# A change to a kernel

A Trainium2 kernel in raw Bass. Each change is traced through the code before it is run; then its result is given, and at the end why.

## The inputs

From the reference program:

~~~python
D_MODEL = 1024
BATCH = 1
SEQ = 512
DEPTH = 1
CHUNK = 64
N_PREV_CHUNKS = 8
BAND = (N_PREV_CHUNKS + 1) * CHUNK
HEAD_DIM = 64
H_A = 8
H_B = 4
V_DIM_B = 2 * HEAD_DIM
W_A = H_A * HEAD_DIM
QK_B = H_B * 2 * HEAD_DIM
W_B = H_B * V_DIM_B
REL_CLIP = 128
N_REL = 2 * REL_CLIP + 1
ROT_DIM = HEAD_DIM // 4
ROPE_THETA = 500000.0
D_FF = 4 * D_MODEL
Q_BLOCK = 128
LN_EPS = 1e-5
RMS_EPS = 1e-5
NEG_INF = -1e30
DEEPNORM_ALPHA = (2.0 * DEPTH) ** 0.25
DEEPNORM_BETA = (8.0 * DEPTH) ** -0.25
N_GATES = 2
IN_COLS = 3 * W_A + 2 * QK_B + W_B + N_GATES * D_MODEL
GDN_HEADS = 4
GDN_HEAD_DIM = 128
GDN_WIDTH = GDN_HEADS * GDN_HEAD_DIM
GDN_CONV = 4
GDN_CHUNK = 64
DIL_HEADS = 8
DIL_HEAD_DIM = 64
DIL_WIDTH = DIL_HEADS * DIL_HEAD_DIM
DIL_PATTERNS = ((128, 1), (512, 4), (2048, 16))
BAND_BLOCK = 128
MIX_WIDTH = GDN_WIDTH + DIL_WIDTH
IN_COLS_2 = 3 * GDN_WIDTH + GDN_WIDTH + 2 * GDN_HEADS + 3 * DIL_WIDTH
D_FF_2 = 2816
FFN_CONV = 3
EPS = 1e-6
_drawn_inputs = setup_inputs
def setup_inputs(seed=0):
    out = dict(first_inputs(seed))
    for name, value in second_inputs(seed + 1).items():
        if name != "x":
            out[name + "_2"] = value
    return out
def setup_inputs(seed=0):
    import zlib
    import numpy as np
    out = dict(_drawn_inputs(seed))
    spreads = {}
    factors = {'b_gate': 5.35,
     'rel_bias': 2.824,
     'lambda_q1': 64.0,
     'lambda_q2': 3.346,
     'lambda_k2': 5.142,
     'subln_g': 3.553,
     'norm1_w_2': 3.73,
     'gdn_norm_w_2': 6.157,
     'norm2_w_2': 10.81,
     'final_norm_w_2': 8.017}
    for name, (base, spread) in spreads.items():
        noise = np.random.default_rng([zlib.crc32(name.encode()), seed]).standard_normal(out[name].shape)
        drawn = base * np.exp(spread * noise) if base else spread * noise
        out[name] = __import__('jax').numpy.asarray(drawn.astype(out[name].dtype))
    for name, factor in factors.items():
        out[name] = (out[name] * factor).astype(out[name].dtype)
    return out
~~~

## The kernel

This version passes the check below. Parts that the changes do not touch are left out, as marked.

~~~python
import math
from contextlib import ExitStack
import numpy as np
import concourse.bass as bass
from concourse import mybir
F32 = mybir.dt.float32
F32R = mybir.dt.float32r
I32 = mybir.dt.int32
ALU = mybir.AluOpType
ACT = mybir.ActivationFunctionType
AX = mybir.AxisListType
S = 512
# ... lines 13 to 53 left out
    mult = ((dist >= 0) & (dist <= 128)).astype(np.float64)
# ... lines 55 to 61 left out
PANELS = [("w_in", i) for u in range(4) for i in (u, 4 + u, 8 + u)]
# ... lines 63 to 66 left out
def ff_order(total, group, ahead):
    seq, done, groups = [], 0, -(-total // group)
# ... lines 69 to 86 left out
PANELS += [qkv_2(11, j) for j in range(3)]
PANELS += [("w_in_2", i) for i in (12, 13, 14, 15)]
PANELS += [("w_o_2", i) for i in range(8)]
for _kind, _i in FF2:
    if _kind == "up":
        PANELS += [("w_up", _i), ("w_up", 22 + _i)]
# ... lines 93 to 98 stand in the diff
LOW_AT = 3
def steps_of(name):
    return {"w_down_end": 6}.get(name, 8)
def k_order(name):
    return (4, 5, 6, 7, 0, 1, 2, 3) if name == "w_o_2" else tuple(range(steps_of(name)))
# ... lines 104 to 108 left out
def order_of_work():
    work, side, later = [], [], []
    st = {"loads": 0, "splits": 0, "lows": 0, "taken": 0, "done": 0}
    def do(*item):
        work.append(item)
# ... lines 114 to 126 left out
    def ready_weights(upto):
        while st["splits"] < min(len(PANELS), upto) and st["splits"] - HL < st["done"]:
            while st["loads"] < min(len(PANELS), st["splits"] + RAW):
                load_weights()
            do("split", st["splits"])
            st["splits"] += 1
    def low_weights(upto=None):
# ... lines 134 to 139 stand in the diff
        ready_weights(n + HL)
        if st["lows"] <= n:
            low_weights()
        st["taken"] += 1
        return n
    def project(name, i, steps=0, flush_at=3, then=None, between=(), low_at=LOW_AT):
# ... lines 146 to 148 left out
        for p, k in enumerate(k_order(name)):
# ... lines 150 to 156 left out
                    do(*item)
            if p < many - 1:
# ... lines 159 to 168 stand in the diff
            do("panel", n)
        many = steps_of(names[0][0])
# ... lines 171 to 261 left out
    first = [take("w_in", i) for i in (0, 4, 8)]
# ... lines 263 to 291 left out
        later.append(lambda u=u: start(side, unit_a, u))
# ... lines 293 to 306 left out
        later.append(lambda u=u: start(side, unit_b, u))
# ... lines 308 to 320 left out
        for half in (range(4), range(4, 8)):
# ... lines 322 to 331 left out
    def residual(name, tag, sums):
        first = project_first([(name, i) for i in range(BEGUN)], 4)
# ... lines 334 to 337 left out
    def layer_norm(norm, high, low):
# ... lines 339 to 351 left out
        for i in range(8):
# ... lines 353 to 363 left out
            if norm == 1:
                do("sum", 2, i)
            if i == 4:
                ready_weights(st["taken"] + HL)
                low_weights()
# ... lines 369 to 378 stand in the diff
                do("down", n)
                if i == 3:
                    do("sum", 1, m)
# ... lines 382 to 490 left out
        later.append(lambda h=h: do("siluend", h))
# ... lines 492 to 494 left out
        for _ in range(7):
# ... lines 496 to 499 left out
        for _ in range(6):
# ... lines 501 to 526 left out
        later.append(lambda h=h: do("siluend", h))
# ... lines 528 to 534 left out
    first = project_first([("w_o_2", i) for i in range(BEGUN)], 0, (
# ... lines 536 to 553 left out
    for kind, i in FF2:
# ... lines 555 to 566 left out
        else:
            if started:
                taps3()
            if i == 2:
                flush()
                first = project_first([("w_down_end", m) for m in range(BEGUN)])
# ... lines 573 to 609 left out
def at(*item):
    return RANK[item]
# ... lines 612 to 654 left out
for _shared, _kinds in SHARED.items():
    _count = 0
    for _item in WORK:
# ... lines 658 to 664 stand in the diff
           "scan1": "C", "scan2": "C", "scano": "Q", "scan2odd": "Q", "gated": "T", "sums2": "S", "rowcopy": "X", "idle": "S"}
SECOND = {"decay2": ("kk", "kq"), "scan2": ("scan2odd",)}
PAIRED = ("inv0", "inva", "invb", "solve", "solvek")
def place_banks():
    rings, bank, before, holds = {"X": (5,), "Q": (7,), "U": (7,)}, {}, {}, {}
    turn = dict.fromkeys("PSTOXQUCDI", 0)
    def place(item):
        ring = RING_OF[item[0]]
        b = rings[ring][turn[ring] % len(rings[ring])]
        turn[ring] += 1
        bank[item] = b
        before[item] = holds.get(b)
# ... lines 677 to 728 left out
GATE_HOMES = (41, 42, 43, 44, 45, 46, 47, 32, 33, 34, 35, 20, 21, 37, 38, 39)
STRIP_B, COS, SIN, ANG, TURN = 36, 37, 38, 39, 40
# ... lines 731 to 736 stand in the diff
DEC, EG, LT, AT, GT = 32, 8, 24, 20, 32
STATE, UU, STRIP_D = 8, 10, 48
# ... lines 739 to 745 stand in the diff
for _name, _n in (("soft", 96), ("freq", 2), ("lam", 8), ("lt", 128), ("sub", 1), ("half", 16), ("warm", 1), ("ss", 32),
                  ("ln", 32), ("rms", 16), ("cw", 48), ("rn", 32), ("ba", 32), ("bet", 16), ("al", 16), ("e1", 16),
# ... lines 748 to 755 left out
    def wait_ge(self, sem, value):
        if value > self.seen.get(sem.name, 0):
            self.e.wait_ge(sem, value)
            self.seen[sem.name] = value
# ... lines 760 to 766 left out
def build(nc, a, out):
    ctx = ExitStack()
# ... lines 769 to 774 stand in the diff
            pass
        Xf = sb("Xf", [128, 12, 512])
        Wraw = sb("Wraw", [128, RAW, 1024])
        Whi = sb("Whi", [128, HL, 1024], F32R)
        Wlo = sb("Wlo", [128, HL, 1024], F32R)
# ... lines 780 to 784 left out
        SG = Signals(nc, ctx)
# ... lines 786 to 790 left out
        def F(i):
            return Fm[:, i, :] if i < XF else Xf[:, i - XF, :]
        def R(i):
# ... lines 794 to 799 stand in the diff
            return sm[:, SM[name] + first:SM[name] + first + n]
        def col(name, i=0):
# ... lines 802 to 814 left out
        def half(r):
# ... lines 816 to 824 left out
        XT, XN = slice(0, 256), slice(256, 512)
# ... lines 826 to 864 left out
        def parts_of(name, i, k):
# ... lines 866 to 872 left out
                return (SG["merged_hi"], at("merge", k)), (SG["merged_lo"], at("mergelow", k))
            if name == "w_ff1":
# ... lines 875 to 881 stand in the diff
                if k < 4:
# ... lines 883 to 886 left out
            j = (8 * (i // 8) if name == "w_down" else 16) + k
            return (SG["hid2_hi"], at("gated2", j)), (SG["hid2_lo"], at("gated2", j))
        def high_part(n, k):
# ... lines 890 to 895 stand in the diff
                for kind in ("plain", "ropein", "gate"):
# ... lines 897 to 900 left out
            if name == "w_o":
# ... lines 902 to 909 stand in the diff
                if i < 16:
                    return SG["zin"], at("silu", i - 12)
                return SG["scaled"], at("scaled", 8 + i % 4, (i - 16) // 4)
            if name == "w_o_2":
# ... lines 914 to 921 stand in the diff
            if j >= 6:
                w.wait_ge(SG["out_p"], j - 5)
            else:
                w.wait_ge(SG["out_v"], j + 1)
# ... lines 926 to 931 stand in the diff
                if PANELS[i[0]][0] == "w_down_end":
                    return [(SG["down2_b"], at("down2b", *i))]
                return [(SG["merge_b"], at("merge", PANELS[i[0]][1]))]
            if kind == "score":
                return [(SG["masked"], at(*item))]
            if kind == "babank":
# ... lines 938 to 999 left out
        def made(u, j):
# ... lines 1001 to 1019 left out
        def affined(norm, j):
            if norm == 0 or j % 2:
                return SG["affine"], at("affine", norm, j)
            return SG["affine_v"], at("affinev", norm, j)
# ... lines 1024 to 1063 left out
        def q_freed(w, u, j):
            if 4 <= u < 8 and j < 2:
                w.wait_ge(SG["scored"], at("score", u - 4, 7))
            if 2 <= u < 8 and j == 2:
                w.wait_ge(SG["vturned"], at("vturn", u - 2))
        def tensor_engine(e):
# ... lines 1070 to 1075 stand in the diff
                if BEFORE[item] is not None:
                    for s, v in let_go(BEFORE[item]):
                        w.wait_ge(s, v)
            for what, *i in WORK:
                if what == "mm":
                    n, k = i
                    name, j = PANELS[n]
                    w.wait_ge(SG["w_hi"], n + 1)
                    w.wait_ge(*low_part(n))
# ... lines 1085 to 1089 left out
                    for part in parts_of(name, j, k):
                        w.wait_ge(*part)
                    b = bank("panelb" if split else "panel", n)
                    hi, lo = (x[:, n % HL, 128 * k:128 * k + 128] for x in (Whi, Wlo))
                    b = b[:, tokens_of(name, j)]
                    xh, xl = (x[:, tokens_of(name, j)] for x in features(name, j, k))
                    order = k_order(name)
                    first = k == order[0] or (split and k == 4)
                    last = k == order[-1]
                    mm(b, lo, xh, first, False)
                    mm(b, hi, xl, False, False)
# ... lines 1101 to 1106 stand in the diff
                        bank_free("panelb", n)
                    hi, lo = (x[:, n % HL, 128 * k:128 * k + 128] for x in (Whi, Wlo))
                    xh, xl = (x[:, LATER] for x in features(*PANELS[n], k))
                    b = bank("panelb", n)[:, LATER]
                    mm(b, lo, xh, k == 0, False)
                    mm(b, hi, xl, False, False)
# ... lines 1113 to 1115 left out
                elif what == "mmhigh":
# ... lines 1117 to 1121 left out
                    high, _ = parts_of(name, j, k)
                    w.wait_ge(*high)
                    hi, lo = (x[:, n % HL, 128 * k:128 * k + 128] for x in (Whi, Wlo))
                    mm(bank("panel", n), hi, features(name, j, k)[0], k == 0, False)
                    w.wait_ge(*((SG["first_lo"], 1) if n == 0 and k < 4 else low_part(n)))
                    mm(bank("panel", n), lo, features(name, j, k)[0], False, False)
                elif what == "mmlow":
                    n, k = i
                    name, j = PANELS[n]
                    _, low = parts_of(name, j, k)
                    w.wait_ge(*low)
                    last = k == steps_of(name) - 1
                    m = mm(bank("panel", n), Whi[:, n % HL, 128 * k:128 * k + 128], features(name, j, k)[1], False, last)
                    if last:
                        m.then_inc(SG["panel"], 1)
                elif what == "vturn":
                    u, = i
                    w.wait_ge(*made(u, 2))
# ... lines 1140 to 1145 left out
                elif what == "score":
# ... lines 1147 to 1149 left out
                    w.wait_ge(*made(u, 0))
                    w.wait_ge(*made(u, 1))
# ... lines 1152 to 1418 left out
                elif what == "gated":
                    h, = i
                    w.wait_ge(*sig("rmsed_g", "rmsn", h))
                    bank_free("gated", h)
                    for _, s in tiles4():
                        m = tr(bank("gated", h)[:, s], F(VTM + h)[:, s])
                    m.then_inc(SG["gated_turned"], 1)
        def scalar_engine(e):
            w = Waits(e)
# ... lines 1428 to 1442 stand in the diff
                    e.dma_start(F(j), a["x"][128 * j:128 * j + 128, :]).then_inc(SG[f"x_landed{j}"], 16)
                elif what == "splitfirst":
                    w.wait_ge(SG["first_landed"], 16)
                    act(Whi[:, 0, 0:512], Wraw[:, 0, 0:512]).then_inc(SG["first_hi"], 1)
                elif what == "xsplit":
                    j, = i
                    w.wait_ge(SG[f"x_landed{j}"], 16)
                    act(R(2 * j), F(j)).then_inc(SG["x_hi"], 1)
# ... lines 1451 to 1462 left out
                elif what == "vturn":
                    u, = i
                    w.wait_ge(SG["vturned"], at("vturn", u))
                    if 4 <= u < 8:
                        w.wait_ge(SG["valued"], at("value", u - 4, 3))
                    if u == 8:
                        w.wait_ge(*sig("baturned", "baturn"))
                    act(F(HOMES[u][3]), bank("vturn", u)).then_inc(SG["vt"], 1)
# ... lines 1471 to 1476 left out
                elif what == "turn":
                    u, j = i
                    n = 128 * (j // 2 + 1)
                    w.wait_ge(SG["turned"], at("turn", u, j))
# ... lines 1481 to 1483 left out
                    act(F(pt_home(u, j))[:, 0:n], bank("turn", u, j)[:, 0:n]).then_inc(SG["pt"], 1)
# ... lines 1485 to 1513 left out
                elif what == "gate":
# ... lines 1515 to 1517 left out
                    w.wait_ge(*sig("half", "halfgate"))
                    if 7 <= j < 11:
                        w.wait_ge(SG["masked"], at("score", 3, 7))
                    if 11 <= j < 13:
                        w.wait_ge(SG["vturned"], at("vturn", 7))
                    if j >= 13:
                        w.wait_ge(SG["roped"], at("rope", panel_of(7, 1)))
                    act(F(GATE_HOMES[j]), b, ACT.Tanh, bias=small("half", j), scale=0.5).then_inc(SG["gate"], 1)
                elif what == "merge":
                    j, = i
                    w.wait_ge(SG["gates_added"], at("merge", j))
                    act(R(2 * j), F(GATE_HOMES[j])).then_inc(SG["merged_hi"], 1)
                elif what == "sum":
# ... lines 1531 to 1535 left out
                    if j == 0:
# ... lines 1537 to 1540 left out
                        act(F(SUM2), sum_src(tag, j), ACT.Square).then_inc(SG["sq"], 1)
                    else:
# ... lines 1543 to 1545 left out
                        cols = sum_cols(tag, j)
                        act(F(SQ + r % 3)[:, cols], sum_src(tag, j)[:, cols], ACT.Square).then_inc(SG["sq"], 1)
# ... lines 1548 to 1551 left out
                elif what == "affine":
# ... lines 1553 to 1555 left out
                    w.wait_ge(SG["y_hi" if norm == 0 else "x2_hi"], j + 1)
                    act(F(j), F(j), ACT.Identity, bias=col(b, j), scale=col(g, j)).then_inc(SG["affine"], 1)
                elif what == "splity":
# ... lines 1559 to 1574 stand in the diff
                    w.wait_ge(*sig("gains", "gains"))
                    act(R(2 * j), F(j), ACT.Identity, bias=small("gains", 8 + j), scale=small("gains", j)).then_inc(SG["x2_hi"], 1)
# ... lines 1577 to 1582 left out
                elif what == "rmsrows" and i[0] != 4:
                    t_, = i
                    of, cols = ("rowcopy", LATER) if t_ == 5 else ("rmsrows", slice(0, 512))
                    w.wait_ge(*sig(of, "rmsrows", t_))
                    act(F({2: R1, 3: R2, 5: R3}[t_])[:, cols], bank(of, t_)[:, cols]).then_inc(SG["a_norm"], 1)
# ... lines 1588 to 1598 left out
                elif what == "tokens2":
# ... lines 1600 to 1603 left out
                    if j < 8:
                        if j > 0:
                            w.wait_ge(SG["sq_rn"], 4 * j)
                        for t, s in tiles4():
                            act(F(27)[:, s], b[:, s], ACT.Square, accum_out=small("rn", 4 * j + t)).then_inc(SG["sq_rn"], 1)
# ... lines 1609 to 1671 left out
                elif what == "sqg":
# ... lines 1673 to 1676 left out
                    for p in range(2):
                        j = 2 * p + s % 2
                        b = (s // 2) % 4
                        act(F(JUNK_D)[:, 256 * (s % 2) + 128 * p:256 * (s % 2) + 128 * p + 128], F(VTM + j)[:, 128 * b:128 * b + 128],
                            ACT.Square, accum_out=small("ss", 8 + 4 * j + b)).then_inc(SG["sq_g"], 1)
# ... lines 1682 to 1691 left out
                elif what == "gated":
                    h, = i
                    if h % 2:
                        w.wait_ge(SG["gatedz"], at("gated", h))
                        for z in (h - 1, h):
                            act(R(gated_home(z)), F(Z[z])).then_inc(SG["gated_hi"], 1)
                elif what == "splitx3":
                    j, = i
                    w.wait_ge(SG["mixed2"], at("mixed2", NTH["w_o_2", j]))
                    act(R(2 * j), F(X2 + j), scale=col("n2", j)).then_inc(SG["x3_hi"], 1)
# ... lines 1702 to 1709 left out
                elif what == "gated2":
                    j, = i
                    g = RANK["conv3", j] - 1
                    w.wait_ge(SG["taps3"], 2 * (g + 1))
# ... lines 1714 to 1720 stand in the diff
                elif what == "final":
                    m, = i
                    w.wait_ge(SG["down2"], at("down2", NTH["w_down_end", m]))
                    x = F(X2 + m)[:, tokens_of("w_down_end", m)]
                    act(x, x, scale=col("nf", m)).then_inc(SG["final"], 1)
                elif what == "finalb":
                    m, = i
                    w.wait_ge(SG["down2_b"], at("down2b", NTH["w_down_end", m]))
                    x = F(X2 + m)[:, LATER]
                    act(x, x, scale=col("nf", m)).then_inc(SG["final_b"], 1)
        def vector_engine(e):
            w = Waits(e)
            steps = [0]
            def tt(o, x, y, op):
                return e.tensor_tensor(o, x, y, op)
            def ts(o, x, s1, op0, s2=None, op1=None):
                if op1 is None:
                    return e.tensor_scalar(o, x, s1, None, op0)
                return e.tensor_scalar(o, x, s1, s2, op0, op1)
            def stt(o, x, s, y, op0, op1):
                return e.scalar_tensor_tensor(out=o, in0=x, scalar=s, in1=y, op0=op0, op1=op1)
            def own(instruction):
                steps[0] += 1
# ... lines 1744 to 1755 stand in the diff
                elif what == "lowfirst":
                    w.wait_ge(SG["first_hi"], 1)
                    tt(Wlo[:, 0, 0:512], Wraw[:, 0, 0:512], Whi[:, 0, 0:512].bitcast(F32), ALU.subtract).then_inc(SG["first_lo"], 1)
                elif what == "xsplit":
                    j, = i
                    w.wait_ge(SG["x_hi"], at("xsplit", j))
                    tt(R(2 * j + 1), F(j), R(2 * j).bitcast(F32), ALU.subtract).then_inc(SG["x_lo"], 1)
# ... lines 1763 to 1824 left out
                    e.tensor_tensor_reduce(p, bank("score", u, j)[:, 0:n], strip[:, 512 - n:512], 1.0, LOW, ALU.add, ALU.max,
                                           mx).then_inc(SG["masked"], 1)
# ... lines 1827 to 1867 left out
                elif what == "feat":
                    u, = i
                    w.wait_ge(SG["feat_hi"], at("feat", u))
                    hi, lo = (x.rearrange("p (r n) -> p r n", n=4) for x in (R(16 + 2 * u), R(17 + 2 * u)))
# ... lines 1872 to 1898 left out
                elif what == "sum":
# ... lines 1900 to 1908 left out
                    if j == 7 and tag < 4:
                        w.wait_ge(SG["sq"], at("sum", tag, 7))
                        w.wait_ge(SG["sum2"], 6 * (tag + 1))
                        tt(F(SUM2), F(SUM2), F(SQ + sq_rank(tag, 7) % 3), ALU.add).then_inc(SG["sum2_last"], 1)
                elif what == "centre":
# ... lines 1914 to 1916 left out
                    w.wait_ge(SG["sq"], at("sum", norm, j))
                    w.wait_ge(*sig("means", "means", norm))
                    tt(F(j), F(j), bank("means", norm), ALU.subtract).then_inc(SG["centred"], 1)
# ... lines 1920 to 1926 left out
                elif what == "lnstat":
# ... lines 1928 to 1930 left out
                    stt(var, bank("lnstat", norm)[:, 0:4], 1e-5, var, ALU.add, ALU.subtract).then_inc(SG["v_norm"], 1)
# ... lines 1932 to 1944 left out
                elif what == "lowy":
                    j, = i
# ... lines 1947 to 1962 stand in the diff
                    b = panel(n)
# ... lines 1964 to 1969 stand in the diff
                        tt(F(m), F(m), b, ALU.add).then_inc(SG["down"], 1)
# ... lines 1971 to 1975 left out
                elif what == "lowx2":
                    j, = i
                    w.wait_ge(*affined(1, j))
                    w.wait_ge(SG["x2_hi"], at("splitx2", j))
                    stt(R(2 * j + 1), F(j), col("n1", j), R(2 * j).bitcast(F32), ALU.mult, ALU.subtract).then_inc(SG["x2_lo"], 1)
                elif what == "wba":
                    w.wait_ge(SG["cg"], 64)
                    b, n1 = F(WBA)[:, 0:256].rearrange("p (k f) -> p k f", k=8), par[:, PCOLS["n1"]:PCOLS["n1"] + 8]
                    tt(b, b, n1.unsqueeze(2).broadcast_to([128, 8, 32]), ALU.mult).then_inc(SG["v_small"], 1)
# ... lines 1985 to 1994 left out
                elif what == "baf":
                    w.wait_ge(SG["betas"], 2)
                    w.wait_ge(*sig("rows", "rmsrows", 2))
                    tt(F(BAF), bank("babank"), F(R1), ALU.mult).then_inc(SG["v_small"], 1)
                elif what == "baturn":
                    w.wait_ge(*sig("baturned", "baturn"))
                    e.tensor_copy(small("ba", 0, 32), bank("baturn")[:, 0:32]).then_inc(SG["v_small"], 1)
# ... lines 2002 to 2111 left out
                elif what == "invb":
# ... lines 2113 to 2117 left out
                    cols = slice(0, 512) if n < 5 else XT
# ... lines 2119 to 2221 left out
                elif what == "gated2":
                    j, = i
                    g = RANK["conv3", j] - 1
                    hi, lo = (R(s) for s in HID2[j % 9])
                    w.wait_ge(SG["hid2_hi"], at("gated2", j))
                    tt(lo, F(C3 + g % 6), hi.bitcast(F32), ALU.subtract).then_inc(SG["hid2_lo"], 1)
                elif what == "down2":
# ... lines 2229 to 2237 left out
                    cols = tokens_of(*PANELS[n])
# ... lines 2239 to 2246 left out
                elif what == "storea":
# ... lines 2248 to 2251 left out
                    tt(x, x, bank("rmsrows", 4)[:, EARLIER], ALU.mult).then_inc(SG["out_a"], 1)
                elif what == "store" and i[0] < 6:
# ... lines 2254 to 2259 left out
                    tt(x, x, bank("rmsrows", 5)[:, LATER], ALU.mult).then_inc(SG["out_v"], 1)
        def pool_engine(e):
            w = Waits(e)
            def tt(o, x, y, op):
                return e.tensor_tensor(o, x, y, op)
# ... lines 2265 to 2267 left out
            for what, *i in WORK:
# ... lines 2269 to 2281 left out
                elif what == "sum":
# ... lines 2283 to 2289 left out
                    if 0 < j < 7:
                        w.wait_ge(SG["sq"], at("sum", tag, j))
                        if j > 1:
# ... lines 2293 to 2298 stand in the diff
                    w.wait_ge(SG["cg"], 64)
                    tt(by_tile(decay_mask(h)), every_tile(cg(G_INC)[:, 0:64], 64), each_column(small("ngc", 4 * h, 4), 64),
                       ALU.add).then_inc(SG["decaymask"], 1)
                elif what == "lower":
# ... lines 2303 to 2307 left out
                    tt(by_tile(inverse(h)[:, XT]), every_tile(cg(G_ID)[:, 0:64], 64), by_tile(F(level_home(h, 0))[:, 0:256]),
                       ALU.subtract).then_inc(SG["xt_first"], 1)
# ... lines 2310 to 2336 left out
                elif what == "store" and i[0] >= 6:
# ... lines 2338 to 2341 left out
                    tt(x, x, F(R3)[:, LATER], ALU.mult).then_inc(SG["out_p"], 1)
        def sync_engine(e):
# ... lines 2344 to 2346 left out
            for what, *i in WORK:
                if what == "load":
                    n, = i
                    name, j = PANELS[n]
                    width = 128 * steps_of(name)
# ... lines 2352 to 2357 stand in the diff
                    else:
                        dma(SG[f"landed{n % RAW}"], Wraw[:, n % RAW, 0:width], a[name][j])
# ... lines 2360 to 2380 left out
                elif what == "strip":
                    u, = i
                    if u >= 2:
                        w.wait_ge(SG["masked"], at("score", u - 2, 7))
                    for m in range(2):
                        dma(SG[f"strip{2 * (u % 2) + m}"], F(32 + 2 * (u % 2) + m), a["relb"][2 * u + m])
                elif what == "subln":
# ... lines 2388 to 2393 stand in the diff
                    dma(SG["cg"], F(WBA)[:, 0:256], a["w_ba"])
                elif what == "splitx2":
                    j, = i
                    w.wait_ge(*affined(1, j))
# ... lines 2398 to 2418 left out
        def _(e):
            sync_engine(e)
        @block.scalar
        def _(e):
            scalar_engine(e)
        @block.vector
        def _(e):
            vector_engine(e)
        @block.gpsimd
        def _(e):
            pool_engine(e)
        @block.tensor
        def _(e):
# ... lines 2432 to 2481 left out
~~~

## The check

Each version is built for the chip and then run in the instruction-level simulator with its race detector on. The run must end, and the outputs must be finite and agree with the reference within bounds. A version can fail by a data race, a semaphore race, a deadlock, NaN or inf, wrong values, a read of memory that it has not written, or a refusal by the build. The simulator fills memory that was never written with NaN and refuses most reads of bytes that still belong to an earlier tile.

## Change 1, to the kernel above

~~~diff
--- before.py
+++ after.py
@@ -93,6 +93,16 @@
     else:
         PANELS += [("w_down" if _i < 2 else "w_down_end", 8 * (_i % 2 if _i < 2 else 0) + m) for m in range(8)]
 NTH = {p: n for n, p in enumerate(PANELS)}
+def doubled(n):
+    name, i = PANELS[n]
+    return name == "w_ff1" and 5 <= i < 31
+PAIRS = [n for n, (_, i) in enumerate(PANELS) if doubled(n) and i % 2 == 1]
+PAIR_NO = {n: r for r, n in enumerate(PAIRS)}
+def pair_of(n):
+    return n - 1 + PANELS[n][1] % 2 if doubled(n) else None
+PRODUCTS = (1, 5, 2, 6, 3, 4, 7)
+def product_end(n, p):
+    return 7 * PAIR_NO[n] + PRODUCTS.index(p) + 1
 RAW = 4
 HL = 4
 BEGUN = 3
@@ -134,6 +144,10 @@
         while st["lows"] < (st["splits"] if upto is None else min(upto, st["splits"])):
             do("low", st["lows"])
             st["lows"] += 1
+    def blocks_of(n, half):
+        do("blocks", n, half)
+        do("blocksplit", n, half)
+        do("blocklow", n, half)
     def take(name, i):
         n = st["taken"]
         assert PANELS[n] == (name, i), (PANELS[n], name, i)
@@ -159,10 +173,55 @@
                 run(side, steps * (p + 1) // many - steps * p // many)
             if p == low_at:
                 low_weights()
+                if n + 2 in PAIRS:
+                    blocks_of(n + 2, 0)
+                if n + 1 in PAIRS:
+                    blocks_of(n + 1, 1)
         if then is not None:
             do(*then)
         run(side, steps - steps * (many - 1) // many)
         return n
+    def seven_up(i, before):
+        n = st["taken"]
+        assert PANELS[n] == ("w_ff1", i) and n in PAIRS
+        ready_weights(n + 2)
+        low_weights(n + 2)
+        st["taken"] += 2
+        follows = n + 2 in PAIRS
+        for bank in ("total", "single", "fifth"):
+            do(bank, n)
+        do("product", n, 1)
+        do("copy", n, 1)
+        do("product", n, 5)
+        do("copy", n, 5)
+        before()
+        ready_weights(n + 3)
+        do("product", n, 2)
+        do("addup", n, 2)
+        low_weights(n + 3)
+        do("product", n, 6)
+        do("copy", n, 6)
+        ready_weights(n + 4)
+        if follows:
+            do("blocks", n + 2, 0)
+            do("blocks", n + 2, 1)
+            do("blocksplit", n + 2, 0)
+        do("product", n, 3)
+        do("addup", n, 3)
+        low_weights(n + 4)
+        if follows:
+            do("blocklow", n + 2, 0)
+        do("relu2", i)
+        do("product", n, 4)
+        do("copy", n, 4)
+        do("product", n, 7)
+        st["done"] = n + 2
+        do("addup", n, 7)
+        do("hidlow", i)
+        if follows:
+            do("blocksplit", n + 2, 1)
+            do("blocklow", n + 2, 1)
+        do("relu2", i + 1)
     def project_first(names, skew=0, between=(), lows=None, apart=False):
         ns = [take(*x) for x in names]
         for n in ns:
@@ -369,10 +428,25 @@
     residual("w_o", "mixed", 0)
     layer_norm(0, "splity", "lowy")
     first = project_first([("w_ff1", i) for i in range(3)], apart=True)
+    do("ring", "P", (3, 7, 1, 2, 4, 0))
+    waiting = []
+    def hidden_lows():
+        while waiting:
+            do("hidlow", waiting.pop())
     for kind, i in FF1:
-        if kind == "up":
+        if kind == "up" and doubled(NTH["w_ff1", i]):
+            if NTH["w_ff1", i] in PAIRS:
+                seven_up(i, hidden_lows)
+                waiting.append(i + 1)
+                if NTH["w_ff1", i] + 2 not in PAIRS:
+                    hidden_lows()
+        elif kind == "up":
             n = first[i] if i < 3 else project("w_ff1", i)
             do("relu2", i)
+            do("hidlow", i)
+            if i == 2:
+                for q in range(4):
+                    do("ysums", q)
         else:
             for m in range(8):
                 n = project("w_ff2", 8 * i + m)
@@ -658,7 +732,7 @@
         for _name in _kinds.get(_item, _kinds.get(_item[0], ())):
             _count += 1
             VALUES[(_name, *_item)] = _shared, _count
-RING_OF = {"panel": "P", "panelb": "P", "score": "S", "babank": "S", "baturn": "S", "vturn": "T", "turn": "T",
+RING_OF = {"total": "P", "single": "P", "fifth": "P", "panel": "P", "panelb": "P", "score": "S", "babank": "S", "baturn": "S", "vturn": "T", "turn": "T",
            "feat": "T", "obank": "O", "vtok": "O", "means": "O", "lnrows": "O", "rmsrows": "O",
            "lnmean": "S", "lnstat": "X", "rmsstat": "X", "tokens2": "U", "turnk": "U", "turnq": "U", "decay1": "D", "kk": "S",
            "kq": "T", "inv0": "D", "inva": "I", "invb": "I", "solve": "I", "solvek": "I",
@@ -731,6 +805,9 @@
 JUNK = 31
 SUM1, SUM2, SQ, SUM1_ALL = 22, 23, 24, 27
 RELU, SQUARE = 28, 31
+BLOCK_HI, BLOCK_LO, BLOCKS, Y_SUMS = 18, 35, 39, 35
+Y_PARTS = (8, 9, 10, 11, 12, 13, 14, 15, 16, 17, 43, 44, 45, 46, 47, 48)
+HID = [(2 * j, 2 * j + 1) for j in range(8)] + [(32, 33)]
 CG, WBA, R1 = 45, 44, 38
 KTM, VTM, QTM, GK, GQ = 0, 4, 8, 12, 16
 CU, CT, BAF = 20, 23, 28
@@ -739,7 +816,6 @@
 Z, ZZ, JUNK_D = (29, 30, 36, 37), (28, 39), 46
 X2 = 12
 U3, C3, R2, R3 = 24, 27, 39, 40
-HID = [(2 * j, 2 * j + 1) for j in range(8)] + [(32, 33)]
 HID2 = [(16 + 2 * j, 17 + 2 * j) for j in range(9)]
 SM = {}
 _at = 0
@@ -769,6 +845,8 @@
     with ctx:
         def sb(name, shape, dt=F32):
             return ctx.enter_context(nc.sbuf_tensor(name, shape, dt))
+        with nc.sbuf_tensor("Er", [128, 49, 512], F32R) as Er:
+            pass
         Fm = sb("Fm", [128, 49, 512])
         Rm = sb("Rm", [128, 22, 512], F32R)
         with nc.sbuf_tensor("Xr", [128, 12, 512], F32R) as Xr:
@@ -794,6 +872,39 @@
             return Rm[:, i, :] if i < 22 else Xr[:, i - 22, :]
         def G(i):
             return Xf[:, i, :]
+        EARLIER, LATER = slice(0, 256), slice(256, 512)
+        def y_part(q, n):
+            return Er[:, Y_PARTS[4 * q + 2 * n], :], Er[:, Y_PARTS[4 * q + 2 * n + 1], :]
+        def moving(q, p):
+            cols = EARLIER if p in (1, 2, 5, 6) else LATER
+            if p in (1, 2, 3):
+                j = q if p == 1 else q + 4
+                return R(16 + 2 * j)[:, cols], R(17 + 2 * j)[:, cols]
+            return tuple(x[:, cols] for x in y_part(q, 0 if p in (5, 7) else 1))
+        def moving_made(q, p):
+            if p in (1, 2, 3):
+                j = q if p == 1 else q + 4
+                return (SG["y_hi"], at("splity", j)), (SG["y_lo"], at("lowy", j))
+            made = 2 * q + (1 if p in (5, 7) else 2)
+            return (SG["y_sum_hi"], made), (SG["y_sum_lo"], made)
+        def two(ap):
+            return ap.rearrange("p n c -> p (n c)")
+        def combined(half):
+            i = 2 * half
+            return (two(Er[:, BLOCK_HI + i:BLOCK_HI + i + 2, :]), two(Er[:, BLOCK_LO + i:BLOCK_LO + i + 2, :]),
+                    two(Fm[:, BLOCKS + i:BLOCKS + i + 2, :]))
+        def stationary(n, p):
+            if p in (1, 2, 4):
+                slot, first = (n % HL, 0 if p == 1 else 512) if p < 3 else ((n + 1) % HL, 512)
+                return tuple(x[:, slot, first:first + 512] for x in (Whi, Wlo))
+            half, first = {5: (0, 0), 6: (0, 512), 3: (1, 0), 7: (1, 512)}[p]
+            return tuple(x[:, first:first + 512] for x in combined(half)[0:2])
+        def copied(n, p):
+            return SG["copied"], 4 * PAIR_NO[n] + (1, 5, 6, 4).index(p) + 1
+        def added(n, p):
+            return SG["added"], 3 * PAIR_NO[n] + (2, 3, 7).index(p) + 1
+        def loaded(n):
+            return SG[f"landed{n % RAW}"], 16 * (n // RAW + 1)
         def bank(*item):
             return banks[BANK[item]][:, :]
         def small(name, first=0, n=1):
@@ -875,7 +986,7 @@
                 return (SG["y_hi"], at("splity", k)), (SG["y_lo"], at("lowy", k))
             if name == "w_ff2":
                 j = 8 * (i // 8) + k
-                return (SG["hid_hi"], at("relu2", j)), (SG["hid_lo"], at("relu2", j))
+                return (SG["hid_hi"], at("relu2", j)), (SG["hid_lo"], at("hidlow", j))
             if name == "w_in_2":
                 return (SG["x2_hi"], at("splitx2", k)), (SG["x2_lo"], at("lowx2", k))
             if name == "w_o_2":
@@ -890,6 +1001,10 @@
             return (SG["first_hi"], 1) if n == 0 and k < 4 else (SG["w_hi"], n + 1)
         def low_part(n):
             return SG["w_lo"], at("low", n)
+        def finished(n):
+            if pair_of(n) is not None:
+                return SG["product"], product_end(pair_of(n), 2 if pair_of(n) == n else 4)
+            return SG["panel"], n + 1 - sum(2 for m in PAIRS if m < n)
         def emptied(n):
             name, i = PANELS[n]
             if name == "w_in":
@@ -902,8 +1017,6 @@
                 return SG["mixed"], at("mixed", n)
             if name == "w_ff1":
                 return SG["relu"], at("relu2", i)
-            if name == "w_ff2":
-                return SG["down"], at("down", n)
             if name == "w_in_2":
                 if i < 12:
                     return SG["convin"], at("convin", CONVS.index(i))
@@ -914,8 +1027,9 @@
                 return SG["mixed2"], at("mixed2", n)
             if name == "w_up":
                 return SG["conv3in"], at("conv3", i)
+            if name == "w_ff2":
+                return SG["down"], at("down", n)
             return SG["down2"], at("down2", n)
-        EARLIER, LATER = slice(0, 256), slice(256, 512)
         def tokens_of(name, j):
             return EARLIER if name == "w_down_end" and j >= 4 else slice(0, 512)
         def store(e, w, j):
@@ -926,6 +1040,12 @@
             e.dma_start(out[128 * j:128 * j + 128, LATER], F(X2 + j)[:, LATER]).then_inc(SG["stored_odd" if j % 2 else "stored"], 16)
         def let_go(item):
             kind, i = item[0], item[1:]
+            if kind == "total":
+                return [added(*i, 7)]
+            if kind == "single":
+                return [added(*i, 2), copied(*i, 4)]
+            if kind == "fifth":
+                return [added(*i, 3)]
             if kind == "panel":
                 return [emptied(*i)]
             if kind == "panelb":
@@ -1070,6 +1190,8 @@
             w = Waits(e)
             def mm(o, l, r, first=True, last=True):
                 return e.matmul(o, l, r, start=first, stop=last)
+            def add(o, l, r, first=False, last=False):
+                return e.matmul(o, l, r, start=first, stop=last, skip_group_check=True)
             def tr(o, x):
                 return e.transpose(o, x, ident)
             def bank_free(*item):
@@ -1101,6 +1223,32 @@
                     m = mm(b, hi, xh, False, last or (name == "w_ab" and k == 3))
                     if last:
                         m.then_inc(SG["panel"], 1)
+                elif what == "product":
+                    n, p = i
+                    r = PAIR_NO[n]
+                    if p in (1, 2, 4):
+                        of = n + 1 if p == 4 else n
+                        w.wait_ge(SG["w_hi"], of + 1)
+                        w.wait_ge(*low_part(of))
+                    else:
+                        w.wait_ge(SG["block_hi"], 2 * r + (1 if p > 4 and p < 7 else 2))
+                        w.wait_ge(SG["block_lo"], 2 * r + (1 if p > 4 and p < 7 else 2))
+                    if p in (1, 2, 5):
+                        bank_free({1: "total", 2: "single", 5: "fifth"}[p], n)
+                    elif p != 4:
+                        w.wait_ge(*copied(n, {6: 1, 3: 5, 7: 6}[p]))
+                    o = bank({1: "total", 6: "total", 7: "total", 2: "single", 4: "single", 5: "fifth", 3: "fifth"}[p], n)
+                    o = o[:, LATER if p == 4 else EARLIER]
+                    hi, lo = stationary(n, p)
+                    for k in range(4):
+                        for part in moving_made(k, p):
+                            w.wait_ge(*part)
+                        xh, xl = moving(k, p)
+                        s = slice(128 * k, 128 * k + 128)
+                        add(o, lo[:, s], xh, p in (1, 2, 5) and k == 0)
+                        add(o, hi[:, s], xl)
+                        m = add(o, hi[:, s], xh, False, k == 3)
+                    m.then_inc(SG["product"], 1)
                 elif what == "mmb":
                     n, k = i
                     if k == 0:
@@ -1428,15 +1576,15 @@
             def act(o, x, func=ACT.Copy, **kw):
                 return e.activation(o, x, func, **kw)
             def panel(n):
-                w.wait_ge(SG["panel"], n + 1)
+                w.wait_ge(*finished(n))
                 return bank("panel", n)
             for what, *i in WORK:
                 if what == "split":
                     n, = i
-                    part = slice(512 if n == 0 else 0, 128 * steps_of(PANELS[n][0]))
-                    w.wait_ge(SG[f"landed{n % RAW}"], 16 * (n // RAW + 1))
+                    part = slice(512 if n == 0 or pair_of(n) == n - 1 else 0, 128 * steps_of(PANELS[n][0]))
+                    w.wait_ge(*loaded(n))
                     if n >= HL:
-                        w.wait_ge(SG["panel"], n - HL + 1)
+                        w.wait_ge(*finished(n - HL))
                     act(Whi[:, n % HL, part], Wraw[:, n % RAW, part]).then_inc(SG["w_hi"], 1)
                 elif what == "loadx" and i[0] in (0, 1):
                     j, = i
@@ -1559,16 +1707,46 @@
                     j, = i
                     w.wait_ge(SG["normed"], at("normed", 0, j))
                     act(R(16 + 2 * j), F(j), ACT.Identity, bias=col("ln1_b", j), scale=col("ln1_g", j)).then_inc(SG["y_hi"], 1)
+                elif what == "blocksplit":
+                    n, half_ = i
+                    r = PAIR_NO[n]
+                    w.wait_ge(SG["blocks_p" if half_ else "blocks"], 2 * r + 2)
+                    if r > 0:
+                        w.wait_ge(SG["product"], product_end(PAIRS[r - 1], 7 if half_ else 6))
+                    hi, _, raw = combined(half_)
+                    act(hi, raw).then_inc(SG["block_hi"], 1)
+                elif what == "ysums":
+                    q, = i
+                    for n in range(2):
+                        w.wait_ge(SG["y_sums"], 4 * q + (2 if n == 0 else 4))
+                        act(y_part(q, n)[0], F(Y_SUMS + 2 * q + n)).then_inc(SG["y_sum_hi"], 1)
+                elif what == "copy":
+                    n, p = i
+                    j = PANELS[n][1] + (p in (4, 5))
+                    w.wait_ge(SG["product"], product_end(n, p))
+                    w.wait_ge(SG["squared"], j - 2)
+                    b = bank({1: "total", 6: "total", 5: "fifth", 4: "single"}[p], n)
+                    act(F(RELU + j % 3)[:, EARLIER if p in (1, 4) else LATER], b[:, LATER if p == 4 else EARLIER]).then_inc(SG["copied"], 1)
                 elif what == "relu2":
                     j, = i
-                    b = panel(NTH["w_ff1", j])
+                    n = NTH["w_ff1", j]
+                    f, g = F(RELU + j % 3), F(SQUARE + j % 3)
+                    if doubled(n):
+                        w.wait_ge(*added(pair_of(n), 3 if pair_of(n) == n else 7))
+                        act(f, f, ACT.Relu).then_inc(SG["relu"], 1)
+                    else:
+                        b = panel(n)
+                        if j >= 3:
+                            w.wait_ge(SG["squared"], j - 2)
+                        act(f, b, ACT.Relu).then_inc(SG["relu"], 1)
+                    w.wait_ge(SG["relu"], j + 1)
                     if j >= 3:
-                        w.wait_ge(SG["squared"], j - 2)
-                    act(F(RELU + j % 3), b, ACT.Relu).then_inc(SG["relu"], 1)
+                        w.wait_ge(SG["hid_lo"], j - 2)
+                    act(g, f, ACT.Square).then_inc(SG["squared"], 1)
                     w.wait_ge(SG["squared"], j + 1)
                     if j >= 9:
-                        w.wait_ge(SG["panel"], NTH["w_ff2", 8 * ((j - 9) // 8) + 7] + 1)
-                    act(R(HID[j % 9][0]), F(SQUARE + j % 3)).then_inc(SG["hid_hi"], 1)
+                        w.wait_ge(*finished(NTH["w_ff2", 8 * ((j - 9) // 8) + 7]))
+                    act(R(HID[j % 9][0]), g).then_inc(SG["hid_hi"], 1)
                 elif what == "splitx2":
                     j, = i
                     w.wait_ge(SG["normed"], at("normed", 1, j))
@@ -1714,7 +1892,7 @@
                     act(F(C3 + g % 6), F(C3 + g % 6), ACT.Silu).then_inc(SG["silu"], 1)
                     w.wait_ge(SG["hidden2"], at("gated2", j))
                     if j >= 9:
-                        w.wait_ge(SG["panel"], NTH["w_down", 8 * ((j - 9) // 8) + 7] + 1)
+                        w.wait_ge(*finished(NTH["w_down", 8 * ((j - 9) // 8) + 7]))
                     act(R(HID2[j % 9][0]), F(C3 + g % 6)).then_inc(SG["hid2_hi"], 1)
                 elif what == "store" and i[0] % 2:
                     store(e, w, *i)
@@ -1744,12 +1922,12 @@
                 instruction.then_inc(SG["v_step"], 1)
                 w.wait_ge(SG["v_step"], steps[0])
             def panel(n, item="panel"):
-                w.wait_ge(SG["panel"], n + 1)
+                w.wait_ge(*finished(n))
                 return bank(item, n)
             for what, *i in WORK:
                 if what == "low":
                     n, = i
-                    part = slice(512 if n == 0 else 0, 128 * steps_of(PANELS[n][0]))
+                    part = slice(512 if n == 0 or pair_of(n) == n - 1 else 0, 128 * steps_of(PANELS[n][0]))
                     w.wait_ge(SG["w_hi"], n + 1)
                     hi, lo = (x[:, n % HL, part] for x in (Whi, Wlo))
                     tt(lo, Wraw[:, n % RAW, part], hi.bitcast(F32), ALU.subtract).then_inc(SG["w_lo"], 1)
@@ -1947,16 +2125,51 @@
                     w.wait_ge(*affined(0, j))
                     w.wait_ge(SG["y_hi"], at("splity", j))
                     tt(R(17 + 2 * j), F(j), R(16 + 2 * j).bitcast(F32), ALU.subtract).then_inc(SG["y_lo"], 1)
-                elif what == "relu2":
-                    j, = i
-                    w.wait_ge(SG["relu"], at("relu2", j))
-                    if j >= 3:
-                        w.wait_ge(SG["hid_hi"], j - 2)
-                    f = F(SQUARE + j % 3)
-                    tt(f, F(RELU + j % 3), F(RELU + j % 3), ALU.mult).then_inc(SG["squared"], 1)
+                elif what == "blocks" and i[1] == 0:
+                    n, _ = i
+                    r = PAIR_NO[n]
+                    s1, s2 = F(BLOCKS), F(BLOCKS + 1)
+                    if r > 0:
+                        w.wait_ge(SG["block_lo"], 2 * r - 1)
+                        w.wait_ge(SG["blocks_p"], 2 * r)
+                    else:
+                        w.wait_ge(SG["y_sum_lo"], 8)
+                    w.wait_ge(*loaded(n))
+                    w.wait_ge(*loaded(n + 1))
+                    tt(s1, Wraw[:, (n + 1) % RAW, 0:512], Wraw[:, (n + 1) % RAW, 512:1024], ALU.add).then_inc(SG["blocks"], 1)
+                    w.wait_ge(SG["blocks"], 2 * r + 1)
+                    tt(s2, s1, Wraw[:, n % RAW, 0:512], ALU.subtract).then_inc(SG["blocks"], 1)
+                elif what == "blocklow":
+                    n, half_ = i
+                    w.wait_ge(SG["block_hi"], 2 * PAIR_NO[n] + half_ + 1)
+                    w.wait_ge(SG["y_sum_lo"], 8)
+                    hi, lo, raw = combined(half_)
+                    tt(lo, raw, hi.bitcast(F32), ALU.subtract).then_inc(SG["block_lo"], 1)
+                elif what == "ysums":
+                    q, = i
+                    for n in range(2):
+                        w.wait_ge(SG["y_sum_hi"], 2 * q + n + 1)
+                        hi, lo = y_part(q, n)
+                        tt(lo, F(Y_SUMS + 2 * q + n), hi.bitcast(F32), ALU.subtract).then_inc(SG["y_sum_lo"], 1)
+                elif what == "hidlow":
+                    j, = i
                     w.wait_ge(SG["hid_hi"], j + 1)
-                    hi, lo = (R(s) for s in HID[j % 9])
-                    tt(lo, f, hi.bitcast(F32), ALU.subtract).then_inc(SG["hid_lo"], 1)
+                    hi, lo = (R(t) for t in HID[j % 9])
+                    tt(lo, F(SQUARE + j % 3), hi.bitcast(F32), ALU.subtract).then_inc(SG["hid_lo"], 1)
+                elif what == "addup":
+                    n, p = i
+                    j = PANELS[n][1] + (p == 7)
+                    f = F(RELU + j % 3)
+                    w.wait_ge(SG["product"], product_end(n, p))
+                    w.wait_ge(*copied(n, {2: 1, 3: 6, 7: 4}[p]))
+                    if p == 7:
+                        x = f.rearrange("p (n c) -> p n c", n=2)
+                        b = bank("total", n)[:, EARLIER].unsqueeze(1).broadcast_to([128, 2, 256])
+                    elif p == 2:
+                        x, b = f[:, EARLIER], bank("single", n)[:, EARLIER]
+                    else:
+                        x, b = f[:, LATER], bank("fifth", n)[:, EARLIER]
+                    tt(x, x, b, ALU.add).then_inc(SG["added"], 1)
                 elif what == "down":
                     n, = i
                     g, m = PANELS[n][1] // 8, PANELS[n][1] % 8
@@ -1964,6 +2177,7 @@
                     if g == 0:
                         w.wait_ge(SG["y_hi"], m + 1)
                         w.wait_ge(SG["y_lo"], m + 1)
+                        w.wait_ge(SG["y_sums"], 16)
                         stt(F(m), F(m), ALPHA, b, ALU.mult, ALU.add).then_inc(SG["down"], 1)
                     else:
                         w.wait_ge(SG["down"], at("down", NTH["w_ff2", 8 * g - 8 + m]))
@@ -2293,6 +2507,28 @@
                             w.wait_ge(SG["sum2"], sum2_count(tag, j) - 1)
                         cols = sum_cols(tag, j)
                         tt(F(SUM2)[:, cols], F(SUM2)[:, cols], F(SQ + sq_rank(tag, j) % 3)[:, cols], ALU.add).then_inc(SG["sum2"], 1)
+                elif what == "ysums":
+                    q, = i
+                    f, b = F(q), F(q + 4)
+                    sums, more = F(Y_SUMS + 2 * q), F(Y_SUMS + 2 * q + 1)
+                    w.wait_ge(*affined(0, q + 4))
+                    tt(sums[:, EARLIER], f[:, LATER], f[:, EARLIER], ALU.subtract).then_inc(SG["y_sums"], 1)
+                    tt(sums[:, LATER], b[:, LATER], f[:, LATER], ALU.subtract).then_inc(SG["y_sums"], 1)
+                    w.wait_ge(SG["y_sums"], 4 * q + 1)
+                    tt(more[:, EARLIER], b[:, LATER], sums[:, EARLIER], ALU.subtract).then_inc(SG["y_sums"], 1)
+                    w.wait_ge(SG["y_sums"], 4 * q + 3)
+                    tt(more[:, LATER], b[:, EARLIER], more[:, EARLIER], ALU.subtract).then_inc(SG["y_sums"], 1)
+                elif what == "blocks" and i[1] == 1:
+                    n, _ = i
+                    r = PAIR_NO[n]
+                    s2, s4, s3 = (F(BLOCKS + j) for j in (1, 2, 3))
+                    if r > 0:
+                        w.wait_ge(SG["block_lo"], 2 * r)
+                    w.wait_ge(SG["blocks"], 2 * r + 2)
+                    w.wait_ge(*loaded(n))
+                    w.wait_ge(*loaded(n + 1))
+                    tt(s3, Wraw[:, n % RAW, 0:512], Wraw[:, (n + 1) % RAW, 0:512], ALU.subtract).then_inc(SG["blocks_p"], 1)
+                    tt(s4, Wraw[:, n % RAW, 512:1024], s2, ALU.subtract).then_inc(SG["blocks_p"], 1)
                 elif what == "decaymask":
                     h, = i
                     w.wait_ge(*sig("kend_arg", "gates2", 5))
@@ -2352,6 +2588,9 @@
                     if n >= RAW:
                         w.wait_ge(SG["w_hi"], n - RAW + 1)
                         w.wait_ge(*low_part(n - RAW))
+                        if pair_of(n - RAW) is not None:
+                            w.wait_ge(SG["blocks"], 2 * PAIR_NO[pair_of(n - RAW)] + 2)
+                            w.wait_ge(SG["blocks_p"], 2 * PAIR_NO[pair_of(n - RAW)] + 2)
                     if n == 0:
                         dma(SG["first_landed"], Wraw[:, 0, 0:512], a[name][j][:, 0:512])
                         dma(SG["landed0"], Wraw[:, 0, 512:width], a[name][j][:, 512:width])
@@ -2388,6 +2627,7 @@
                     dma(SG["strip_bd"], F(STRIP_B), a["strips"][:, 0:512])
                 elif what == "gdnconsts":
                     w.wait_ge(SG["gates_added"], at("merge", 7))
+                    w.wait_ge(SG["product"], product_end(PAIRS[-1], 7))
                     for t in range(3):
                         width = min(512, N_G * 128 - 512 * t)
                         dma(SG["cg"], F(CG + t)[:, 0:width], a["cg"][:, 512 * t:512 * t + width])
~~~

### Trace

1. Hunks in order.
- `doubled`, `PAIRS`, `product_end`: w_ff1 panels 5..30 form 13 pairs (i = 5, 7, ..., 29).
- `blocks_of`, `project`, `seven_up`, FF1 loop: new items blocks, blocksplit, blocklow, product, copy, addup, hidlow, ysums; ring "P" becomes (3,7,1,2,4,0).
- `RING_OF`: three banks per pair.
- Constants: BLOCK_HI 18..21, BLOCK_LO 35..38, BLOCKS 39..42, Y_SUMS 35..42, Y_PARTS 8..17 and 43..48.
- `Er`: a float32r view, freed at once, lying over `Fm`.
- Helpers `moving`, `stationary`, `combined`, `copied`, `added`, `finished`, `let_go`.
- Tensor "product"; scalar split, blocksplit, ysums, copy, relu2 (Square moves here); vector low, blocks 0, blocklow, ysums, hidlow, addup, down; pool ysums, blocks 1; sync load and gdnconsts waits.

2. Space. `Er` is released before `Fm` is taken, as with `Xr` and `Xf`; no growth. New operands: pool touches SBUF only; each vector addup has one PSUM input; each matmul writes 256 fp32 columns of one bank.

3. Algebra. A11, A12 are the halves of panel n; A21, A22 those of n+1; B11 = f E, B12 = f L, B21 = b E, B22 = b L. s1 = A21+A22, s2 = s1−A11, s3 = A11−A21, s4 = A12−s2. T1 = B12−B11, T3 = B22−B12, T2 = B22−T1, last = B21−T2. p1 = A11·B11, p2 = A12·B21, p5 = s1·T1, p6 = s2·T2, p3 = s4·B22, p7 = s3·T3, p4 = A22·(B21−T2). `combined(1)` holds rows 41, 42 = s4, s3, matching `3: (1, 0), 7: (1, 512)`. C11 = p1+p2; C12 = (p1+p6)+(p5+p3); C21 = p4+(p1+p6+p7); C22 = p5+(p1+p6+p7). These are the Winograd forms. The split of panel n+1 covers only 512:1024, and p4 reads only that half.

4. Written-bits. p6, p7 add to "total" and p3 to "fifth" without start, after a started first product. p4 writes `single[:, LATER]` without start. The Trainium skill, page "PSUM — Partial Sum Buffer", states that a first matmul clears the bits of the whole bank on the written quadrants; p2's start did so, so p4's first matmul overwrites. The values hold.

5. Bank readers against writers. p6 waits `copied(n,1)`, p3 `copied(n,5)`, p7 `copied(n,6)`. p4 on "single" has no wait of its own against addup 2, which reads that bank. Does anything order them? p3 waits only copied 5 and block counts. For r = 0: `block_lo >= 2` comes from blocklow items issued before addup 2 on the vector queue. p4 waits `low_part(n+1)`; `low_weights(n + 2)` at the head of `seven_up` puts that low before addup 2. So no direct wait on `added` exists. An indirect chain is tested next.

6. Chain from addup 2 to p4. Tensor order: 1, 5, 2, 6, 3, 4, 7. Waits of p6: block_hi/lo 2r+1, copied 1 (`product >= 7r+1`), y sums. Waits of p3: block 2r+2, `copied(n,5)` = 4r+2, y parts. Waits of p4: `w_hi >= n+2`, `low(n+1)`, y sums. Every one is produced by an item placed before `do("addup", n, 2)` in WORK: blocksplit and blocklow (n,1) at the end of the previous pair, copy 5 before product 2. None depends on addup 2. The item `do("copy", n, 6)` does not gate p3 or p4. So p4 writes columns 256:512 of the "single" bank while vector may read columns 0:256 of it: `x, b = f[:, EARLIER], bank("single", n)[:, EARLIER]`. The bytes are disjoint, but the same skill page warns that a tensor write and a vector read in one bank and quadrant collide even on disjoint columns. In time, two products (24 matmuls) lie between the end of p2 and p4, so overlap is unlikely but unordered. The reverse pair, copy 4 (scalar read, LATER) against addup 2 (vector read), is unordered by the same argument.

7. Other same-bank pairs. Copy 6 against addup 7 on "total": addup 7 waits `copied(n,4)` = 4r+4, above copy 6. Copy 5 against addup 3: addup 3 waits `copied(n,6)`. `let_go("single")` names both readers; "total" and "fifth" end in their last addup. With six banks, pair r+2 reuses those of pair r through `bank_free`. These close.

8. RELU buffers. i = 5: copy 1 writes F(30) E after `squared >= 3`; copy 5 (j = 6) writes F(28) L after `squared >= 4`, the Square of j = 3, its last reader. addup 2 waits copied 1; addup 3 waits copied 6; addup 7 waits copied 4, covering copy 5. relu2(5) waits `added` 3r+2, covering addup 2 on one counter; relu2(6) waits 3r+3. Square waits `hid_lo >= j-2`: hidlow order is 5, 6 (in `before()`), 7, ascending; relu2(8) needs hidlow 5 and 6... count 6 means hidlow 5, issued earlier. No cycle.

9. Block buffers. Vector blocks (r): waits `block_lo >= 2r-1` (reader of rows 39, 40) and `blocks_p >= 2r` (pool's read of s2). Pool blocks waits `block_lo >= 2r`; blocklow (n,1) was issued earlier, at the end of the previous pair or by `project` through `blocks_of`. blocksplit (n+2,0) waits p6 of pair r and sits before p3, after p6: no cycle. blocklow writes lo after `block_hi`, which carries that product wait. First pair: rows 35..42 held Y_SUMS; vector waits `y_sum_lo >= 8`, pool inherits it through `blocks >= 2`. Pool's own reads of `more` rows precede `y_sums` 16, reached via y_sum_hi 8.

10. Weights. blocks (n+2) needs loads n+2, n+3: `ready_weights(n + 4)` splits up to n+3, gated by `splits - HL < done` with done = n: n+3−4 < n holds. Loads issued reach splits+RAW−1 = n+6, whose sync wait on slot n+2 needs `blocks` of pair n+2, which needs only earlier loads. Split n+4 waits `finished(n)` = p2, last reader of slot n in count (p1, p2); n+5 waits p4. Loads in `project` for the first pair rest on left-out lines 114 to 126. `finished` for plain panels subtracts two per earlier pair, matching "panel" increments, which products do not make.

11. ysums on pool waits `affined(0, q+4)`, a scalar counter above q. Of rows 35..48, the gate homes were consumed by merge before w_o and the norm; "down" waits `y_sums >= 16` before overwriting F(m); gdnconsts waits the last product before writing rows 44..47. Readers of rows 8..17 in left-out lines cannot be checked, nor the placing of bank 7 in the new ring.

12. Weighing. Arithmetic, counts and SBUF hand-overs close. The one open finding is the "single" bank: p4's write and copy 4's read have no chain from addup 2, on any schedule, first at the pair i = 5. The accesses are byte-disjoint, so it shows only as a bank conflict, which the check counts as a data race. The forecast is that failure, with a pass as the clear alternative if only overlapping bytes or actual time overlap are flagged.

Verdict before the run: it fails with a data race (chance of passing: 42 in 100).

### Result

The version failed with a data race.

~~~text
PsumBankConflict: PSUM bank conflict (core 0): PE WRITE(bank2) and the earlier DVE READ(bank2) both use PSUM bank 2, partitions 0-31, and nothing orders them: the earlier instruction is DVE instruction #533 and engine PE is only synchronized with DVE instructions through #531.
Prior Instruction I-4143 : DVE TensorTensor wait:S[s_copied]>=1 out=[dt.float32@Fm_set+15360:[[25088, 128], [1, 256]]] in=[dt.float32@Fm_set+15360:[[25088, 128], [1, 256]], dt.float32@bank2_set:[[512, 128], [1, 256]]] op=AluOpType.add  update:S[s_added]++1
Current Instruction I-8844 :  PE Matmult wait:S[s_w_lo]>=63 out=[dt.float32@bank2_set+256:[[512, 128], [1, 256]]] in=[dt.float32r@Er_set+5376:[[25088, 128], [1, 256]], dt.float32r@Wlo_set+2560:[[4096, 128], [1, 128]]] start_tensor_calc=False stop_tensor_calc=False tile_size=(128, 128) tile_position=(0, 0) 
~~~

## Trying a fix

Steps 5, 6 and 12 already found this fault. Row 30 and `s_copied>=1` mark `addup 2` of pair 0, DVE #533 reading bank2. `s_w_lo>=63`, bank2+256 and Er+5376 (row 10, `LATER`) mark the first matmul of p4. Only `added(n, 2)` orders them.

~~~diff
--- before.py
+++ after.py
@@ -1236,5 +1236,7 @@
                     if p in (1, 2, 5):
                         bank_free({1: "total", 2: "single", 5: "fifth"}[p], n)
-                    elif p != 4:
+                    elif p == 4:
+                        w.wait_ge(*added(n, 2))
+                    else:
                         w.wait_ge(*copied(n, {6: 1, 3: 5, 7: 6}[p]))
                     o = bank({1: "total", 6: "total", 7: "total", 2: "single", 4: "single", 5: "fifth", 3: "fifth"}[p], n)
~~~

The wait `added >= 3r+1` puts p4 after the vector read; copy 4 follows p4's product count, so that reader pair closes too. `addup 2` stands before product 4 in WORK and needs only p2 and copy 1, so no cycle arises. Every other bank hand-over in the pair has its wait. What remains is a hidden second fault in bank 7's use or in rows 8 to 21, whose earlier owners rest partly on left-out lines. Chance of passing: 85 in 100.

The patched version passed the check.

The run confirms that the missing order is cured with the change kept whole; the patched version was not run on a chip. The wait gives up only p4's freedom to start before `addup 2` ends. "Only `added(n, 2)` orders them" is false: `added(n, 3)` also would. "so that reader pair closes too" is false: copy 4 was already ordered, by `relu2`'s earlier wait. No second fault showed in the rows that rested on left-out lines.

## Why change 1 failed

The rule comes from the Trainium skill, page "PSUM — Partial Sum Buffer": two engines on one bank and quadrant must be ordered, even on disjoint columns. Before the change each w_ff1 panel had a bank of its own, reused only after `emptied`. A chip is exposed too (not run): only the duration of 24 matmuls separates the accesses, and an overlap raises `PSUM_COLLISION` and mostly gives the reader wrong data.

The trace in hindsight. Steps 5 and 6 decided it.

Two slips were corrected inside the trace. Step 5's "p3 waits only copied 5 and block counts" omits `y_hi` and `y_lo`, which step 6 lists. Step 8's "needs hidlow 5 and 6" is wrong: `hid_lo >= 6` is met by hidlow 5.

Step 6 places blocksplit and blocklow (n,1) "at the end of the previous pair". That is false for pair 0, the one that failed: `project` issues them through `blocks_of`. They still stand before `addup 2`, so the finding holds.

Step 7's "pair r+2 reuses those of pair r" holds only where no w_ff2 panels come between, an order that is left out. Steps 10 and 11 also rest partly on left-out lines; the patched version passed with those parts unchanged.

The failing run settles step 12's doubt: disjoint columns are flagged. Steps 6 and 12 are wrong about a second fault, copy 4 against addup 2. `do("relu2", i)` comes before `do("copy", n, 4)` on the scalar queue and waits for `added` 3r+2, which covers addup 2 at 3r+1.

To carry over. When a change packs two matmul outputs into different columns of one PSUM bank, check that the later matmul is ordered, by its own wait or by a chain, against every ScalarE or VectorE access to that bank in the same quadrants. A branch that exempts one product from the bank wait is the place to look.
